# A change to a kernel

A Trainium2 kernel in raw Bass. Each change is traced through the code before it is run; then its result is given, and at the end why.

## The inputs

From the reference program:

~~~python
D_MODEL = 1024
BATCH = 1
SEQ = 512
DEPTH = 2
CHUNK = 64
ROPE_THETA = 10000.0
EPS = 1e-6
NEG = -1e30
N_BRANCH = 3
A_HEADS = 8
A_KV_HEADS = 2
A_HEAD_DIM = 64
A_WINDOW = 128
A_WIN_CHUNKS = A_WINDOW // CHUNK
A_WIDTH = A_HEADS * A_HEAD_DIM
A_KV_WIDTH = A_KV_HEADS * A_HEAD_DIM
B_HEADS = 4
B_KEY_DIM = 64
B_VAL_DIM = 128
B_GATE_RANK = 16
B_GATE_TAU = 16.0
B_KW = B_HEADS * B_KEY_DIM
B_WIDTH = B_HEADS * B_VAL_DIM
C_HEADS = 8
C_Q_RANK = 256
C_KV_RANK = 128
C_NOPE = 64
C_ROPE = 32
C_V = 64
C_WIDTH = C_HEADS * C_V
Q_BLOCK = 128
IN_SIZES = (
    A_WIDTH, A_KV_WIDTH, A_KV_WIDTH, A_WIDTH,
    B_KW, B_KW, B_WIDTH, B_GATE_RANK, B_WIDTH,
    C_Q_RANK, C_KV_RANK, C_ROPE, C_WIDTH,
    N_BRANCH * D_MODEL,
)
IN_WIDTH = sum(IN_SIZES)
kernel_name = "hybrid_swa_gla_mla_gated_merge"
_drawn_inputs = setup_inputs
def setup_inputs(seed: int = 0) -> dict:
    key = jax.random.key(seed)
    ks = jax.random.split(key, 18)
    f32 = jnp.float32
    def nrm(k, shape, scale):
        return jax.random.normal(k, shape, f32) * scale
    return {
        "x": nrm(ks[0], (BATCH, SEQ, D_MODEL), 1.0),
        "norm_g": 1.0 + nrm(ks[1], (DEPTH, D_MODEL), 0.02),
        "w_in": nrm(ks[2], (DEPTH, D_MODEL, IN_WIDTH), D_MODEL ** -0.5),
        "a_sinks": nrm(ks[3], (DEPTH, A_HEADS), 0.5),
        "w_oa": nrm(ks[4], (DEPTH, A_WIDTH, D_MODEL), A_WIDTH ** -0.5),
        "w_alpha": nrm(ks[5], (DEPTH, B_GATE_RANK, B_KW), B_GATE_RANK ** -0.5),
        "b_alpha": nrm(ks[6], (DEPTH, B_KW), 0.1),
        "b_head_g": 1.0 + nrm(ks[7], (DEPTH, B_VAL_DIM), 0.02),
        "w_ob": nrm(ks[8], (DEPTH, B_WIDTH, D_MODEL), B_WIDTH ** -0.5),
        "cq_g": 1.0 + nrm(ks[9], (DEPTH, C_Q_RANK), 0.02),
        "w_uq": nrm(ks[10], (DEPTH, C_Q_RANK, C_HEADS * (C_NOPE + C_ROPE)), C_Q_RANK ** -0.5),
        "ckv_g": 1.0 + nrm(ks[11], (DEPTH, C_KV_RANK), 0.02),
        "w_ukv": nrm(ks[12], (DEPTH, C_KV_RANK, C_HEADS * (C_NOPE + C_V)), C_KV_RANK ** -0.5),
        "w_oc": nrm(ks[13], (DEPTH, C_WIDTH, D_MODEL), C_WIDTH ** -0.5),
        "w_out": nrm(ks[14], (DEPTH, D_MODEL, D_MODEL), D_MODEL ** -0.5),
        "final_g": 1.0 + nrm(ks[15], (D_MODEL,), 0.02),
    }
def setup_inputs(seed=0):
    import zlib
    import numpy as np
    out = dict(_drawn_inputs(seed))
    spreads = {}
    factors = {'norm_g': 2.807,
     'a_sinks': 64.0,
     'b_alpha': 2.679,
     'b_head_g': 6.168,
     'cq_g': 8.0,
     'ckv_g': 8.0,
     'final_g': 8.214}
    for name, (base, spread) in spreads.items():
        noise = np.random.default_rng([zlib.crc32(name.encode()), seed]).standard_normal(out[name].shape)
        drawn = base * np.exp(spread * noise) if base else spread * noise
        out[name] = __import__('jax').numpy.asarray(drawn.astype(out[name].dtype))
    for name, factor in factors.items():
        out[name] = (out[name] * factor).astype(out[name].dtype)
    return out
~~~

## The kernel

This version passes the check below. Parts that the changes do not touch are left out, as marked.

~~~python
from contextlib import ExitStack
import numpy as np
import concourse.bass as bass
from concourse import mybir
F32 = mybir.dt.float32
F32R = mybir.dt.float32r
ALU = mybir.AluOpType
ACT = mybir.ActivationFunctionType
AX_X = mybir.AxisListType.X
DEPTH, D, S, CHUNK, P = 2, 1024, 512, 64, 128
EPS, NEG = 1e-6, -1e30
KT = D // P
TT = S // P
NC = S // CHUNK
A_HEADS, A_KV, A_DH = 8, 2, 64
GROUP = A_HEADS // A_KV
B_HEADS, B_DK, B_DV, B_RANK, B_TAU = 4, 64, 128, 16, 16.0
C_HEADS, C_QR, C_KVR, C_NOPE, C_ROPE, C_V = 8, 256, 128, 64, 32, 64
C_DH = C_NOPE + C_ROPE
A_SCALE, C_SCALE = A_DH ** -0.5, C_DH ** -0.5
BR = 512 // P
# ... lines 22 to 27 left out
PG = [18, 34, 53]
PM = [22, 38, 57]
PO = [30, 49, 65]
PUKV, PUQ = 46, 47
PW = 69
# ... lines 33 to 38 stand in the diff
        return 0
    if any(o <= p < o + 4 for o in PO):
        return 2
    return {PUKV: 8, PUQ: 3, PUQ + 1: 3}.get(p, 1)
def first_output(p):
    return sum(outputs_of(q) for q in range(p))
def act_reads(p, o):
    return (p == PUKV and o % 2 == 0) or (p, o) == (PUQ, 2) or p == PUQ + 1
def by_act(r):
    return sum(first_output(p) + o < r for p in (PUKV, PUQ, PUQ + 1) for o in range(outputs_of(p)) if act_reads(p, o))
# ... lines 49 to 62 left out
C_SETS = (((1, 0, 0), (1, 1, 256)), ((0, 0, 0), (2, 0, 128)), ((0, 1, 0), (2, 1, 128)), ((3, 0, 0),), ((3, 1, 0),))
MIXED = (1, 2)
def make_schedule():
    todo = [("begin", 0)]
    def piece(*ps):
        for p in ps:
            for q in range(4):
                todo.append(("quarter", 4 * p + q))
# ... lines 71 to 137 left out
    for j in range(4, 8):
        piece(m + j)
        step(("tanh", 4 + j))
    def quarters(n):
        for _ in range(min(n, len(fill))):
            q = fill.pop(0)
            todo.append(("quarter", q))
            g = gate_index(q // 4)
            if q % 4 == 3 and g is not None:
                b, j = g
                todo.append(("tanh", 12 * b + j))
                if 1 <= j < BR:
                    todo.append(("silu", BR * b + j - 1))
# ... lines 151 to 221 stand in the diff
PARAMS = 20
IDENT, LATER, MEMBER = 0, 128, 256
K_TABLE = 258
CONSTS = 258 + 2 * TT * C_ROPE // 2
class Signal:
    def __init__(self, ctx, nc, name, per_layer, before=0):
        self.sem = ctx.enter_context(nc.semaphore(name))
        self.per_layer, self.before = per_layer, before
    def at(self, layer, n):
        assert n > 0 or self.before > 0, "a wait on a register's value needs it above zero"
        return layer * self.per_layer + (self.before + max(n, 1 - self.before))
def build_hybrid_trunk(nc, x_t, pieces, params, alpha, tables, consts, final_g, out, k_rope_dram):
    with ExitStack() as ctx:
        def sb(name, shape, dt=F32):
            return ctx.enter_context(nc.sbuf_tensor(name, shape, dt))
        def sig(name, per_layer, before=0):
            return Signal(ctx, nc, name, per_layer, before)
        xt = sb("xt", [P, KT, S])
        act_hi = sb("act_hi", [P, KT, S], F32R)
        act_lo = sb("act_lo", [P, KT, S], F32R)
        raw = sb("raw", [P, RAW, 1024])
        w_hi = sb("w_hi", [P, HL, 1024], F32R)
        w_lo = sb("w_lo", [P, HL, 1024], F32R)
        gates = sb("gates", [P, 12, S])
        merged = sb("merged", [P, KT, S])
        y_hi = sb("y_hi", [P, BR, S], F32R)
# ... lines 248 to 255 stand in the diff
        y_pre = sb("y_pre", [P, S])
        con = sb("con", [P, CONSTS])
        par_all = sb("par_all", [P, DEPTH, PARAMS])
        alpha_all = sb("alpha_all", [P, DEPTH, B_HEADS * B_DK])
        ones_r = sb("ones_r", [P, P], F32R)
        eps = sb("eps", [P, 1])
        rstd_nat = sb("rstd_nat", [P, TT])
        decay = sb("decay", [P, 2 * NC])
        neg_sink = sb("neg_sink", [P, A_HEADS])
        top = sb("top", [P, 2, A_HEADS])
        neg_top = sb("neg_top", [P, 2, A_HEADS])
        sink_exp = sb("sink_exp", [P, TT, A_HEADS])
        sums = sb("sums", [P, TT, A_HEADS])
# ... lines 269 to 280 stand in the diff
        v_as = bank_a[:, 5632:6144].rearrange("p (t n) -> p t n", t=TT)
        q_n = bank_a[:, 0:2048].rearrange("p (g f n) -> p g f n", g=2, f=2)
        q_r = bank_a[:, 2048:3072].rearrange("p (g n) -> p g n", g=2)
        v_c = bank_a[:, 4096:6144].rearrange("p (t n) -> p t n", t=TT)
        sq = [merged[:, 0, :], merged[:, 1, :]]
# ... lines 286 to 290 left out
        totals = work[:, 6, 0:256]
        o_nat = [work[:, b, :] for b in range(4)]
# ... lines 293 to 302 left out
        ring = [ctx.enter_context(nc.psum_tensor(f"ring{i}", [P, S], F32)) for i in range(3)]
        quad = ctx.enter_context(nc.psum_tensor("nat", [P, 4, S], F32))
        nat = [quad[:, i, :] for i in range(4)]
        aux = ctx.enter_context(nc.psum_tensor("aux", [P, S], F32))
        o_bank = aux
        nat_gate = quad[:, :, 256:512]
        o_t = o_bank[:, :].rearrange("p (f n) -> p f n", f=BR)
# ... lines 310 to 355 left out
        read_done, read_sq, head_sum = sig("read_done", 4), sig("read_sq", 4), sig("head_sum", 4)
        head_std, head_nat, head_turned = sig("head_std", 1), sig("head_nat", 4), sig("head_turned", B_HEADS)
        y_pre_set, y_hi_set, y_lo_set = sig("y_pre_set", B_HEADS), sig("y_hi_set", 12), sig("y_lo_set", 12)
        gate_tanh, silu_set = sig("gate_tanh", 36), sig("silu_set", 12)
        n_sets = len(C_SETS)
        n_steps = TT * A_KV + 4 * n_sets
        scores_done = sig("scores_done", n_steps)
# ... lines 363 to 370 stand in the diff
        merge_hi, merge_lo = sig("merge_hi", KT), sig("merge_lo", KT)
        x_turned, rows_placed, gain_loaded = sig("x_turned", 0), sig("rows_placed", 0), sig("gain_loaded", 0)
        rows_done, rows_added, rows_sq = sig("rows_done", 0), sig("rows_added", 0), sig("rows_sq", 0)
        rows_gained, rows_bias, rows_std, rows_rstd = (sig("rows_gained", 0), sig("rows_bias", 0), sig("rows_std", 0),
                                                       sig("rows_rstd", 0))
        scaled_dve, scaled_act = sig("scaled_dve", 0), sig("scaled_act", 0)
        HALF = D // 2
        x_blocks = bank_a[:, 0:4096].rearrange("p (m t j c) -> p t m j c", m=4, t=TT, j=KT)
        x_rows = bank_g[:, :].rearrange("p (t d) -> p t d", t=TT)
# ... lines 380 to 382 left out
        squares = work[:, 0:TT, :]
        row_ss, row_bias, row_rstd = sums[:, :, 0:2], recip[:, 0:TT], recip[:, TT:2 * TT]
        out_sent = [sig("out_sent_sp", 0), sig("out_sent_act", 0)]
        NA = TT * A_KV
# ... lines 387 to 392 stand in the diff
                sp.dma_start(xt[:, j, :], x_t[:, j, :]).then_inc(x_loaded[j].sem, 16)
                if j == 2:
                    for n in range(2, 4):
                        p, cols = HEADS[n]
                        sp.dma_start(raw[:, p, cols], pieces[p, :, cols]).then_inc(head_loaded[n].sem, 16)
                elif j in (3, 4):
                    sp.dma_start(raw[:, j - 3, 512:1024], pieces[j - 3, :, 512:1024]).then_inc(raw_loaded[j - 3].sem, 16)
            sp.dma_start(raw[:, 2, :], pieces[2]).then_inc(raw_loaded[2].sem, 16)
            sp.wait_ge(lo_split.sem, 1)
            sp.dma_start(raw[:, 0, :], pieces[RAW]).then_inc(raw_loaded[0].sem, 16)
            sp.dma_start(rope[:, :, :], tables).then_inc(setup_loaded.sem, 16)
            sp.dma_start(con[:, :], consts).then_inc(setup_loaded.sem, 16)
            sp.dma_start(alpha_all[:, :, :], alpha).then_inc(setup_loaded.sem, 16)
            for n in range(RAW + 1, DEPTH * PIECES):
                layer, p = divmod(n - RAW, PIECES)
                if p in (PQA[1] + 3, PQA[3] + 3):
                    pair = (PQA[1] + 3, PQA[3] + 3).index(p)
                    sp.wait_ge(rope_out.sem, rope_out.at(layer, 6 + 2 * pair))
                    for hh in range(GROUP):
                        for half in range(2):
                            sp.dma_start(q_a[64 * pair + 32 * half:64 * pair + 32 * half + 32, hh, :],
                                         work[32 * hh:32 * hh + 32, 4 + half, :]).then_inc(q_placed.sem, 16)
                elif p == PUKV + 3:
                    sp.wait_ge(k_rope_saved.sem, k_rope_saved.at(layer, 16))
# ... lines 417 to 435 stand in the diff
                sp.dma_start(raw[:, n % RAW, :], pieces[n]).then_inc(raw_loaded[n % RAW].sem, 16)
            for t in range(TT):
                sp.wait_ge(scaled_dve.sem, t + 1)
                sp.dma_start(out[t, :, HALF:D], out_second[:, t, :]).then_inc(out_sent[0].sem, 16)
                if t < TT - 1:
                    sp.wait_ge(scaled_act.sem, t + 1)
                    sp.dma_start(out[t, :, 0:HALF], out_first[:, t, :]).then_inc(out_sent[0].sem, 16)
            sp.wait_ge(out_sent[0].sem, 16 * (2 * TT - 1))
            sp.wait_ge(out_sent[1].sem, 16)
        @block.tensor
        def _(pe):
            def project(layer, quarter):
                p, part = divmod(quarter, 4)
# ... lines 449 to 454 left out
                if natural:
                    group, width = (PN1, 432) if p in PN1 else (PN2, 512)
# ... lines 457 to 466 left out
                for n in range(lo, hi):
                    o, k, kw = jobs[n]
                    if natural:
                        bank = nat[o]
# ... lines 471 to 525 left out
            def last_rows():
# ... lines 527 to 542 left out
                for n in range(2):
                    pe.wait_ge(lo_split.sem, lo_split.at(layer, PW + 4 + n + 1))
                    for k in (2 * n, 2 * n + 1):
                        for t in range(TT):
                            mm = row_tile(PW + 4 + n, k, t, banks[t])
                    mm.then_inc(proj_done.sem, 1)
                for t in range(TT):
                    for n in range(2, 4):
                        if t == 0:
                            pe.wait_ge(lo_split.sem, lo_split.at(layer, PW + 4 + n + 1))
                        for k in (2 * n, 2 * n + 1):
                            mm = row_tile(PW + 4 + n, k, t, banks[t])
                    mm.then_inc(rows_done.sem, 1)
            def first_pieces():
                jobs = [(p, k) for p in range(2) for k in range(2)] + [(p, k) for k in range(2, KT) for p in range(2)]
                for p, k in jobs:
# ... lines 559 to 577 left out
                        pe.wait_ge(x_lo.sem, x_lo.at(0, k + 1))
                    mm = pe.matmul(ring[p][:, :], hi, act_lo[:, k, :], start=False, stop=k == KT - 1)
                    if k == KT - 1:
                        mm.then_inc(proj_done.sem, 1)
            def aux_bank(layer, u):
# ... lines 583 to 593 stand in the diff
                pe.matmul(aux[:, 0:256], warm[:, 0:P], warm[:, 0:256], start=True, stop=True)
            pe.wait_ge(ones_set.sem, 1)
            pe.sem_inc(proj_done.sem, proj_done.before)
            pe.sem_inc(act_used.sem, act_used.before)
            for layer in range(DEPTH):
                u = 0
                for name, i in SCHEDULE:
                    if name == "quarter" and layer == DEPTH - 1 and i // 4 >= PW:
                        if i == 4 * PW:
                            last_rows()
                        continue
                    if name == "quarter" and layer == 0 and i // 4 < 2:
# ... lines 606 to 611 left out
                    if (name, i) == ("rms", 0):
# ... lines 613 to 617 left out
                        mm = pe.matmul(aux[:, :], ones_r[:, :], lat_lo[:, 1, :], start=False, stop=True)
                    elif name == "rstd_nat":
                        aux_bank(layer, u)
                        pe.wait_ge(rstd_set.sem, rstd_set.at(layer, 1))
                        for t in range(TT):
                            mm = pe.transpose(aux[:, t * P:(t + 1) * P], rstd[:, t * P:(t + 1) * P], ident)
                    elif name == "turn_ab":
                        aux_bank(layer, u)
                        pe.wait_ge(k_ab_rot.sem, k_ab_rot.at(layer, 2))
                        for t in range(TT):
                            mm = pe.transpose(aux[0:48, t * P:(t + 1) * P], k_ab[:, t, :], ident)
# ... lines 629 to 640 left out
                    elif name == "gla_end":
                        aux_bank(layer, u)
                        if i == 0:
                            for t in range(TT):
                                mm = pe.matmul(aux[32 * t:32 * t + 32, 0:256], member, log_a[:, t, :], start=True, stop=True)
                        else:
                            for j in range(2):
                                mm = pe.transpose(aux[:, j * P:(j + 1) * P], totals[:, j * P:(j + 1) * P], ident)
                    elif name == "latent":
# ... lines 650 to 652 left out
                        mm = pe.matmul(aux[:, :], ones_r[:, :], lat_lo[:, 2 * i, :], start=False, stop=True)
                    elif name == "gla_state":
                        pe.wait_ge(v_b_set.sem, v_b_set.at(layer, TT))
                        for t in range(TT):
                            for j in range(B_HEADS // 2):
                                for c, h in ((c, 2 * j + r) for c in range(2) for r in range(2)):
                                    rows = slice(CHUNK * c, CHUNK * (c + 1))
                                    half = slice(64 * (h % 2), 64 * (h % 2) + 64)
                                    col = t // 2 * 256 + j * P
                                    mm = pe.matmul(nat[2 * (t % 2) + c][half, col:col + P],
                                                   k_dec[rows, t, h * B_DK:(h + 1) * B_DK],
                                                   v_b[rows, t, h * B_DV:(h + 1) * B_DV], start=True, stop=True)
                            mm.then_inc(state_in.sem, 1)
                    elif name == "gla_read":
                        pe.wait_ge(state_set.sem, state_set.at(layer, 2 * NC))
                        for t in range(TT):
                            for pair in range(2):
                                for c, r in ((c, r) for c in range(2) for r in range(2)):
                                    rows, cs = slice(64 * r, 64 * r + 64), slice(t * P + 64 * c, t * P + 64 * c + 64)
                                    col = (t % 2 * 2 + pair) * B_DV
                                    mm = pe.matmul(nat[2 * (t // 2) + r][64 * c:64 * c + 64, col:col + B_DV],
                                                   q_b[rows, pair, cs], state[rows, 2 * t + c, pair, :], start=True, stop=True)
                            mm.then_inc(read_done.sem, 1)
                    elif name == "gla_turn":
                        for k, h in enumerate(HEAD_ORDER):
                            pair, r = divmod(h, 2)
                            pe.wait_ge(head_nat.sem, head_nat.at(layer, 2 if k < 2 else 4))
                            for t in range(TT):
                                col = (t % 2 * 2 + pair) * B_DV
# ... lines 682 to 688 stand in the diff
                        for qt in (2 * i, 2 * i + 1):
                            for hh in range(GROUP):
                                for c in range(2):
                                    q0 = qt * P + c * CHUNK
                                    k0, skip = (q0 - CHUNK, 0) if q0 else (0, CHUNK)
                                    for g in range(A_KV):
                                        rows = slice(64 * g, 64 * g + 64)
                                        mm = pe.matmul(nat[2 * (qt % 2) + g][c * 64:c * 64 + 64, hh * P + skip:(hh + 1) * P],
                                                       q_a[rows, hh, q0:q0 + CHUNK],
                                                       k_a[rows, k0:q0 + CHUNK], start=True, stop=True)
# ... lines 699 to 705 stand in the diff
                            pe.wait_ge(ring_act.sem, ring_act.at(layer, by_act(first_output(PUQ + 2))))
                            pe.wait_ge(k_rope_placed.sem, k_rope_placed.at(layer, 64))
                            pe.wait_ge(q_rope_placed.sem, q_rope_placed.at(layer, 256))
                        for qt, g, col in C_SETS[i]:
                            ts, n = slice(qt * P, (qt + 1) * P), (qt + 1) * P
                            for part in range(3):
                                for a in range(4):
                                    rows = slice(32 * a, 32 * a + 32)
                                    q, k = ((q_n[rows, g, part, ts], k_n[rows, g, part, 0:n]) if part < 2 else
                                            (q_r[rows, g, ts], k_r[rows, 0:n]))
# ... lines 716 to 758 stand in the diff
                        mm.then_inc(aux_ready.sem, 1)
                        u += 1
        @block.scalar
        def _(act):
            def split_hi(layer, p):
# ... lines 764 to 766 left out
                nc.scalar.activation(w_hi[:, n % HL, :], raw[:, n % RAW, :], ACT.Copy).then_inc(hi_split.sem, 1)
            def rms_of(layer, u, place, dst, n, tmp):
                act.wait_ge(aux_ready.sem, aux_ready.at(layer, u + 1))
                nc.scalar.activation(tmp, aux[:, :], ACT.Ln, scale=1.0 / n, bias=eps[:, 0:1]).then_inc(log_set.sem, 1)
                act.wait_ge(log_set.sem, log_set.at(layer, place + 1))
                nc.scalar.activation(dst, tmp, ACT.Exp, scale=-0.5).then_inc(rough_set.sem, 1)
            def std_of(layer, u, dst, n):
                act.wait_ge(aux_ready.sem, aux_ready.at(layer, u + 1))
                nc.scalar.activation(dst, aux[:, :], ACT.Sqrt, scale=1.0 / n, bias=eps[:, 0:1]).then_inc(aux_free.sem, 1)
# ... lines 776 to 785 left out
            def split_x(layer, j):
# ... lines 787 to 791 left out
                nc.scalar.activation(act_hi[:, j, :], xt[:, j, :], ACT.Copy,
                                     scale=par_all[:, layer, G_X + j:G_X + j + 1]).then_inc(x_hi.sem, 1)
# ... lines 794 to 813 left out
            for layer in range(DEPTH):
                u = 0
                for name, i in SCHEDULE:
# ... lines 817 to 911 left out
                    elif name == "gla_end":
# ... lines 913 to 915 left out
                        else:
                            for j in range(2):
                                one = nc.scalar.activation(decay[:, NC * j:NC * j + NC].rearrange("p (t c) -> p t c", t=TT),
                                                           aux[:, j * P:(j + 1) * P].rearrange("p (t m) -> p t m", t=TT)[:, :, 0:2],
                                                           ACT.Exp)
                            one.then_inc(aux_free.sem, 1)
# ... lines 922 to 925 left out
                    elif name == "latent_hi":
                        for n in ((0, 1), (2,))[i]:
                            act.wait_ge(lat_norm.sem, lat_norm.at(layer, n + 1))
                            nc.scalar.activation(lat_hi[:, n, :], latent[:, n, :], ACT.Copy).then_inc(lat_hi_set.sem, 1)
                    elif name == "gla_read":
                        act.wait_ge(read_done.sem, read_done.at(layer, 4))
                        act.wait_ge(k_rope_saved.sem, k_rope_saved.at(layer, 16))
                        for b in HEAD_ORDER:
                            nc.scalar.activation(o_sq[b], nat[b][:, :], ACT.Square).then_inc(read_sq.sem, 1)
                    elif name == "gla_norm":
                        nc.scalar.preload_act_table_set(LN_EXP)
                        act.wait_ge(head_sum.sem, head_sum.at(layer, 4))
                        nc.scalar.activation(head_ln, head_ss, ACT.Ln, scale=1.0 / B_DV, bias=eps[:, 0:1]).then_inc(log_set.sem, 1)
                        act.wait_ge(log_set.sem, log_set.at(layer, 4))
                        nc.scalar.activation(head_rs, head_ln, ACT.Exp, scale=-0.5).then_inc(rough_set.sem, 1)
                    elif name == "gla_hi":
                        h = HEAD_ORDER[i]
                        act.wait_ge(y_pre_set.sem, y_pre_set.at(layer, i + 1))
                        nc.scalar.activation(y_hi[:, h, :], work[:, 4 + i % 2, :], ACT.Copy).then_inc(y_hi_set.sem, 1)
                    elif name == "score_a":
# ... lines 946 to 952 stand in the diff
                                for hh in range(GROUP):
                                    h = GROUP * g + hh
                                    one = nc.scalar.activation(prob[k][:, hh * P:(hh + 1) * P],
                                                               nat[k][:, hh * P:(hh + 1) * P], ACT.Exp, scale=A_SCALE,
                                                               bias=neg_top[:, qt % 2, h:h + 1],
                                                               accum_out=sums[:, qt, h:h + 1])
                                one.then_inc(exp_done.sem, 1)
                    elif name == "score_c":
# ... lines 961 to 984 stand in the diff
                            act.wait_ge(proj_done.sem, proj_done.at(layer, signals_before(PO[i // TT] + 4)))
                        nc.scalar.activation(tokens_of(i, y_hi), pre_of(i), ACT.Copy).then_inc(y_hi_set.sem, 1)
                    if (name, i) in AUX:
                        u += 1
            nc.scalar.preload_act_table_set(SQRT)
            act.wait_ge(rows_sq.sem, TT)
            for t in range(TT):
# ... lines 992 to 999 left out
                nc.scalar.activation(out_first[:, t, :], out_first[:, t, :], ACT.Copy,
                                     scale=row_rstd[:, t:t + 1]).then_inc(scaled_act.sem, 1)
# ... lines 1002 to 1004 left out
        def _(dve):
# ... lines 1006 to 1094 left out
            for layer in range(DEPTH):
                u = 0
                for name, i in SCHEDULE:
# ... lines 1098 to 1242 left out
                    elif name == "score_c":
                        par2, parts = i % 2, C_SETS[i]
                        dve.wait_ge(scores_done.sem, scores_done.at(layer, NA + 4 * i + 4))
                        for qt, g, col in parts:
                            end = col + (qt + 1) * P
                            one = nc.vector.memset(quad[0:64, :, end - 64:end], NEG)
                        one.then_inc(masked.sem, 1)
                        dve.wait_ge(masked.sem, masked.at(layer, A_KV + i + 1))
                        tops, negs = (t[:, par2, 0:4 * len(parts)].rearrange("p (s a) -> p s a", a=4) for t in (top, neg_top))
                        for k in range(2):
                            pair = slice(2 * k, 2 * k + 2)
                            for n, (qt, g, col) in enumerate(parts):
                                one = nc.vector.tensor_reduce(tops[:, n, pair], quad[:, pair, col:col + (qt + 1) * P], AX_X,
                                                              ALU.max, negate=True)
                            one.then_inc(top_set.sem, 1)
# ... lines 1258 to 1260 left out
                    elif name == "divide_a":
                        for g in range(A_KV):
                            n = 2 * i + g
                            dve.wait_ge(exp_done.sem, exp_done.at(layer, n + 1))
                            heads = slice(g * GROUP, (g + 1) * GROUP)
                            nc.vector.tensor_tensor(recip[:, heads], sums[:, i, heads], sink_exp[:, i, heads],
                                                    ALU.add).then_inc(denom_set.sem, 1)
                            dve.wait_ge(denom_set.sem, denom_set.at(layer, 2 * n + 1))
                            nc.vector.reciprocal(recip[:, heads], recip[:, heads]).then_inc(denom_set.sem, 1)
                            dve.wait_ge(denom_set.sem, denom_set.at(layer, 2 * n + 2))
                            p4 = prob[2 * (i % 2) + g].rearrange("p (h n) -> p h n", h=GROUP)
                            nc.vector.tensor_tensor(p4, p4, recip[:, heads].unsqueeze(2).broadcast_to([P, GROUP, P]),
                                                    ALU.mult).then_inc(divided.sem, 1)
                    elif name == "divide_c":
                        for k in range(2):
                            dve.wait_ge(exp_done.sem, exp_done.at(layer, NA + 4 * i + 2 * k + 2))
                            for n, (qt, g, col) in enumerate(C_SETS[i]):
                                h, c = 4 * g + 2 * k, 4 * n + 2 * k
# ... lines 1279 to 1290 stand in the diff
                    elif name == "y_lo":
                        dve.wait_ge(y_hi_set.sem, y_hi_set.at(layer, BR + i + 1))
                        nc.vector.tensor_tensor(tokens_of(i, y_lo), pre_of(i), tokens_of(i, y_hi).bitcast(F32),
                                                ALU.subtract).then_inc(y_lo_set.sem, 1)
                    elif name in ("value_a", "gate_a"):
                        dve.wait_ge(value_done.sem, value_done.at(layer, i + 1))
                        gate_branch(layer, i).then_inc(o_read.sem, 1)
                    elif name == "value_c" and i != TT - 1:
                        dve.wait_ge(value_done.sem, value_done.at(layer, TT + i + 1))
                        gate_branch(layer, TT + min(i, TT - 1)).then_inc(o_read.sem, 1)
                    elif name == "quarter" and i % 4 == 1:
# ... lines 1302 to 1419 left out
    def put(layer, p, w, cols, tiles=None):
# ... lines 1421 to 1447 left out
        quarters = [(4 * g + a, 32 * f + r) for g in range(2) for f in range(2) for a in range(4) for r in range(32)]
# ... lines 1449 to 1464 left out
    for n, dim in enumerate((A_DH, C_ROPE)):
# ... lines 1466 to 1518 left out
~~~

## The check

Each version is built for the chip and then run in the instruction-level simulator with its race detector on. The run must end, and the outputs must be finite and agree with the reference within bounds. A version can fail by a data race, a semaphore race, a deadlock, NaN or inf, wrong values, a read of memory that it has not written, or a refusal by the build. The simulator fills memory that was never written with NaN and refuses most reads of bytes that still belong to an earlier tile.

## Change 1, to the kernel above

~~~diff
--- before.py
+++ after.py
@@ -33,6 +33,7 @@
 PIECES = 77
 RAW = HL = 3
 LATE = 2
+TURN_PARTS = 16
 WARM = 6
 def outputs_of(p):
     if p in PN1 or p in PN2:
@@ -151,71 +152,79 @@
                 if j == BR - 1:
                     todo.append(("silu", BR * b + j))
     fill = [4 * p + q for p in [*range(PO[0], PO[0] + 4), *range(PG[1], PG[1] + 12)] for q in range(4)]
-    quarters(28)
-    for y in range(2):
-        todo.append(("score_a", y))
-        if y == 1:
-            todo.append(("value_a", 0))
-            quarters(1)
-            todo.append(("y_hi", 0))
-            quarters(1)
-            todo.append(("divide_a", 2))
-            todo.append(("y_lo", 0))
-        else:
-            quarters(2)
-            todo.append(("divide_a", 0))
-        quarters(3)
-        todo.append(("divide_a", 2 * y + 1))
-        quarters(3)
-        if y == 1:
-            todo.append(("value_a", 1))
-        todo.append(("turn_a", y))
-        quarters(3 - 2 * y)
-    todo.append(("y_hi", 1))
-    quarters(1)
-    todo.append(("y_lo", 1))
-    todo.append(("values_a", 2))
-    for y in range(2, TT):
-        todo.append(("gate_a", y))
-        quarters(1)
-        todo.append(("y_hi", y))
-        quarters(1)
-        todo.append(("y_lo", y))
-    quarters(len(fill))
+    def spread(events):
+        done = 0
+        for at, *steps in events:
+            quarters(at - done)
+            done = at
+            todo.extend(steps)
+        quarters(len(fill))
+    spread((
+        (24, ("score_a", 0)),
+        (29, ("divide_a", 0), ("turn_a", 0)),
+        (32, ("divide_a", 1), ("turn_a", 1)),
+        (34, ("score_a", 1)),
+        (41, ("divide_a", 2)),
+        (44, ("value_a", 0)),
+        (45, ("y_hi", 0), ("turn_a", 2)),
+        (46, ("y_lo", 0), ("divide_a", 3), ("turn_a", 3)),
+        (47, ("value_a", 1)),
+        (48, ("y_hi", 1)),
+        (49, ("y_lo", 1)),
+        (56, ("values_a", 2), ("gate_a", 2)),
+        (57, ("y_hi", 2)),
+        (58, ("y_lo", 2), ("gate_a", 3)),
+        (59, ("y_hi", 3)),
+        (60, ("y_lo", 3))))
     last_gate = todo.pop()
     piece(PUKV)
     todo.append(last_gate)
-    piece(PUQ, PUQ + 1, *range(PO[1], PO[1] + 4))
-    fill = [4 * p + q for p in range(PG[2], PG[2] + 12) for q in range(4)]
-    quarters(9)
-    for y in range(len(C_SETS)):
-        todo.append(("score_c", y))
-        if y > 0:
-            todo.append(("value_c", y - 1))
-        quarters(1)
-        todo.append(("divide_c", y))
-        quarters(1)
-        if 0 < y < TT:
-            todo.append(("y_hi", TT + y - 1))
-        quarters(3)
-        if 0 < y < TT:
-            todo.append(("y_lo", TT + y - 1))
-        todo.append(("turn_c", y))
-        quarters(1 if y > 0 else 2)
-    todo.append(("value_c", len(C_SETS) - 1))
-    quarters(1)
-    todo.append(("y_hi", 2 * TT - 1))
-    quarters(2)
-    todo.append(("y_lo", 2 * TT - 1))
-    todo.append(("turn_x", 0))
-    quarters(3)
-    todo.append(("turn_x", 1))
-    quarters(len(fill))
+    piece(PUQ, PUQ + 1, *range(PO[1], PO[1] + 2))
+    fill = [4 * p + q for p in [PO[1] + 2, PO[1] + 3, *range(PG[2], PG[2] + 12)] for q in range(4)]
+    spread((
+        (2, ("score_c", 0)),
+        (7, ("divide_c", 0)),
+        (9, ("turn_c", 0)),
+        (10, ("score_c", 1)),
+        (15, ("divide_c", 1)),
+        (17, ("turn_c", 1)),
+        (18, ("score_c", 2)),
+        (23, ("divide_c", 2)),
+        (25, ("turn_c", 2)),
+        (26, ("value_c", 0)),
+        (27, ("y_hi", TT), ("score_c", 3)),
+        (28, ("y_lo", TT)),
+        (29, ("value_c", 1)),
+        (30, ("y_hi", TT + 1)),
+        (31, ("y_lo", TT + 1)),
+        (32, ("divide_c", 3)),
+        (34, ("turn_c", 3)),
+        (35, ("value_c", 2), ("score_c", 4)),
+        (36, ("y_hi", TT + 2)),
+        (38, ("y_lo", TT + 2)),
+        (40, ("divide_c", 4)),
+        (43, ("turn_c", 4)),
+        (44, ("value_c", 3)),
+        (45, ("turn_x", 0)),
+        (47, ("turn_x", 1)),
+        (52, ("value_c", 4)),
+        (53, ("y_hi", 2 * TT - 1)),
+        (55, ("y_lo", 2 * TT - 1))))
     piece(*range(PO[2], PO[2] + 4), *range(PW, PW + KT - 1))
     for q in range(4):
         step(("quarter", 4 * (PIECES - 1) + q), ("split_x", 2 * q), ("split_x", 2 * q + 1))
     return todo
 SCHEDULE = make_schedule()
+def make_sends():
+    ready = [("turn_a", 1), ("turn_a", 3)] + [("turn_c", y) for y in range(len(C_SETS))]
+    behind = [("turn_a", 1), ("turn_a", 3), ("turn_c", 0), ("values_a", 2)] + [("value_c", y) for y in range(len(C_SETS) - 2)]
+    sends = {}
+    for n in range(len(ready)):
+        at = max(SCHEDULE.index(ready[n]), SCHEDULE.index(behind[n]))
+        quarter = [i for name, i in SCHEDULE[:at] if name == "quarter"][-1] + 1
+        sends.setdefault(quarter // 4 + (2 if quarter % 4 < 2 else 3), []).append(n)
+    return sends
+SENDS = make_sends()
 AUX = [s for s in SCHEDULE if s[0] in ("rms", "rstd_nat", "gla_end", "latent", "turn_ab")]
 HEAD_ORDER = (0, 2, 1, 3)
 G_X, G_BH, G_CQ, G_CKV, SINKS = 0, 8, 9, 11, 12
@@ -248,8 +257,8 @@
         y_lo = sb("y_lo", [P, BR, S], F32R)
         bank_g = sb("bank_g", [P, 4096])
         bank_a = sb("bank_a", [P, 6144])
-        lat_hi = sb("lat_hi", [P, 3, S], F32R)
-        lat_lo = sb("lat_lo", [P, 3, S], F32R)
+        lat = sb("lat", [P, 6 * S], F32R)
+        lat_hi, lat_lo = (lat[:, 3 * S * i:3 * S * i + 3 * S].rearrange("p (a n) -> p a n", a=3) for i in range(2))
         rope = sb("rope", [P, 4, S])
         rstd = sb("rstd", [P, S])
         work = sb("work", [P, 7, S])
@@ -269,12 +278,16 @@
         recip = sb("recip", [P, A_HEADS])
         ones, ident = ones_r[:, :].bitcast(F32), con[:, IDENT:IDENT + P]
         later, member = con[:, LATER:LATER + P], con[:, MEMBER:MEMBER + 32]
-        prob, prob_t = [work[:, i, :] for i in range(4)], [*(work[:, 4 + i, :] for i in range(3)), bank_a[:, 3072:3584]]
+        prob = [*(work[:, i, :] for i in range(3)), bank_a[:, 3072:3584]]
+        blocks = work[:, 3:7, :].rearrange("p j (k h r) -> p j k h r", k=4, h=GROUP)
+        turned = [bank_g[:, 0:2048], bank_g[:, 2048:4096], lat[:, 0:2048].bitcast(F32)]
+        turned_a = [t.rearrange("p (c i k a r n) -> p c i k a r n", c=2, i=2, k=4, a=2, r=2) for t in turned]
+        turned_c = [t.rearrange("p (i k h n) -> p i k h n", i=4, k=4, h=TT) for t in turned]
         k_dec = bank_g[:, 0:1024].rearrange("p (t n) -> p t n", t=TT)
         v_b = bank_g[:, 1024:3072].rearrange("p (t n) -> p t n", t=TT)
         q_b = bank_g[:, 3072:4096].rearrange("p (t n) -> p t n", t=2)
         k_n = bank_g[:, 0:2048].rearrange("p (g f n) -> p g f n", g=2, f=2)
-        k_r = bank_g[:, 2048:2560]
+        k_r = bank_a[:, 3584:4096]
         q_a = bank_a[:, 0:2048].rearrange("p (h n) -> p h n", h=GROUP)
         k_a = bank_a[:, 4096:4608]
         v_a = bank_a[:, 5120:5632].rearrange("p (t n) -> p t n", t=TT)
@@ -363,8 +376,10 @@
         masked = sig("masked", A_KV + n_sets)
         top_set = sig("top_set", 2 * TT + 2 * n_sets)
         neg_top_set, exp_done = sig("neg_top_set", TT + 2 * n_sets), sig("exp_done", n_steps)
-        turn_done, turn_out, value_done = sig("turn_done", n_steps), sig("turn_out", n_steps), sig("value_done", TT + n_sets)
-        denom_set, divided = sig("denom_set", 2 * TT * A_KV + 2 * n_sets), sig("divided", n_steps)
+        blocks_set, turned_placed = sig("blocks_set", n_steps), sig("turned_placed", 16 * TURN_PARTS * (2 + n_sets))
+        value_done = sig("value_done", TT + n_sets)
+        denom_set, divided = sig("denom_set", 2 * TT * A_KV + 2 * n_sets), sig("divided", TT * A_KV + 2 * n_sets)
+        divided_act = sig("divided_act", 2 * n_sets)
         o_read = sig("o_read", 2 * TT, 1)
         sink_neg = sig("sink_neg", 1)
         merged_set = sig("merged_set", 2 * KT)
@@ -387,6 +402,11 @@
         LN_EXP, SQRT = "natural_log_exp_and_others", "sqrt_and_others"
         SETUP = 16 * 3
         block = ctx.enter_context(nc.Block())
+        def place_blocks(engine, group, part):
+            i, j = divmod(part, 4)
+            dst = turned[group if group < 2 else 2 - group % 2]
+            engine.dma_start(dst[32 * j:32 * j + 32, S * i:S * i + S],
+                             work[32 * i:32 * i + 32, 3 + j, :]).then_inc(turned_placed.sem, 16)
         @block.sync
         def _(sp):
             for j in range(KT):
@@ -417,19 +437,28 @@
                     sp.wait_ge(read_done.sem, read_done.at(layer, 4))
                     for a in range(GROUP):
                         sp.dma_start(k_r[32 * a:32 * a + 32, :], k_rope_dram).then_inc(k_rope_placed.sem, 16)
-                elif p == PUQ + 5:
+                elif p == PUQ + 4:
                     sp.wait_ge(rope_out.sem, rope_out.at(layer, 10))
                     for g, half, a in ((g, half, a) for g in range(2) for half in range(2) for a in range(GROUP)):
                         sp.dma_start(q_r[32 * a + 16 * half:32 * a + 16 * half + 16, g, :],
                                      work[64 * g + 16 * a:64 * g + 16 * a + 16, 2 * half, :]).then_inc(q_rope_placed.sem, 16)
+                for group in SENDS.get(p, ()):
+                    sp.wait_ge(blocks_set.sem, blocks_set.at(layer, 4 * group + 4))
+                    if group < 2:
+                        sp.wait_ge(read_done.sem, read_done.at(layer, 4))
+                    elif group > 2:
+                        sp.wait_ge(value_done.sem, value_done.at(layer, TT + group - 3))
+                    for n_part in range(TURN_PARTS):
+                        place_blocks(sp, group, n_part)
                 if layer == DEPTH - 1 and PW <= p < PW + 4:
                     m = p - PW
                     sp.wait_ge(x_turned.sem, KT)
+                    sp.wait_ge(value_done.sem, value_done.at(layer, TT + n_sets))
                     for b in range(4):
                         sp.dma_start(x_rows[32 * m:32 * m + 32, :, 256 * b:256 * b + 256],
                                      bank_a[32 * b:32 * b + 32, 1024 * m:1024 * m + 1024].rearrange("p (t d) -> p t d", t=TT)
                                      ).then_inc(rows_placed.sem, 16)
-                elif layer == DEPTH - 1 and p == PW + 4:
+                if layer == DEPTH - 1 and p == PW + 4:
                     sp.wait_ge(merge_lo.sem, merge_lo.at(layer, KT))
                     sp.dma_start(gain, final_g).then_inc(gain_loaded.sem, 16)
                 sp.wait_ge(lo_split.sem, n - RAW + 1)
@@ -583,11 +612,13 @@
                 pe.wait_ge(aux_free.sem, aux_free.at(layer, u))
             def value_a(i, bank):
                 for h in range(A_KV):
-                    pt = prob_t[2 * (i % 2) + h].rearrange("p (a r c n) -> p r c a n", a=2, r=2, c=2)
                     for c in range(2):
                         for r in range(2):
-                            mm = pe.matmul(bank[r * 64:r * 64 + 64, 2 * h:2 * h + 2, c * 64:c * 64 + 64],
-                                           (v_as, v_a)[c][:, i, h * A_DH:(h + 1) * A_DH], pt[:, r, c], start=True, stop=True)
+                            out_view = bank[r * 64:r * 64 + 64, 2 * h:2 * h + 2, c * 64:c * 64 + 64]
+                            mm = pe.matmul(out_view.rearrange("p a (i n) -> p a i n", i=2),
+                                           (v_as, v_a)[c][:, i, h * A_DH:(h + 1) * A_DH],
+                                           turned_a[i // 2][:, c, :, 2 * (i % 2) + h, :, r, :].rearrange("p i a n -> p a i n"),
+                                           start=True, stop=True)
                 return mm
             pe.wait_ge(warm_set.sem, 1)
             for _ in range(WARM):
@@ -682,7 +713,7 @@
                                 mm = pe.transpose(nat[h][:, t * P:(t + 1) * P], o_nat[2 * (t // 2) + r][:, col:col + B_DV], ident)
                             mm.then_inc(head_turned.sem, 1)
                     elif name == "score_a":
-                        ready, n = (y_pre_set, B_HEADS) if i == 0 else (turn_out, 4)
+                        ready, n = (y_pre_set, B_HEADS) if i == 0 else (exp_done, 4)
                         pe.wait_ge(ready.sem, ready.at(layer, n))
                         if i == 0:
                             pe.wait_ge(q_placed.sem, q_placed.at(layer, 256))
@@ -699,7 +730,7 @@
                                         if hh == GROUP - 1 and c == 1:
                                             mm.then_inc(scores_done.sem, 1)
                     elif name == "score_c":
-                        pe.wait_ge(turn_out.sem, turn_out.at(layer, NA + 4 * i))
+                        pe.wait_ge(exp_done.sem, exp_done.at(layer, NA + 4 * i))
                         if i == 0:
                             pe.wait_ge(o_read.sem, o_read.at(layer, TT))
                             pe.wait_ge(proj_free.sem, proj_free.at(layer, by_dve(first_output(PUQ + 2))))
@@ -716,43 +747,31 @@
                                     mm = pe.matmul(nat[a][:, col:col + n], q, k, start=part == 0, stop=part == 2)
                                     if part == 2 and col + n == S:
                                         mm.then_inc(scores_done.sem, 1)
-                    elif name == "turn_c":
-                        for a in range(4):
-                            pe.wait_ge(divided.sem, divided.at(layer, NA + 4 * i + a + 1))
-                            for b in range(TT):
-                                mm = pe.transpose(nat[a][:, b * P:(b + 1) * P], prob[a][:, b * P:(b + 1) * P], ident)
-                            mm.then_inc(turn_done.sem, 1)
-                    elif name == "turn_a":
-                        for k in range(4):
-                            pe.wait_ge(divided.sem, divided.at(layer, 4 * i + k + 1))
-                            for b in range(GROUP):
-                                mm = pe.transpose(nat[k][:, b * P:(b + 1) * P], prob[k][:, b * P:(b + 1) * P], ident)
-                            mm.then_inc(turn_done.sem, 1)
                     elif name == "value_a":
                         if i == 0:
                             pe.wait_ge(v_shifted.sem, v_shifted.at(layer, 32))
                             pe.wait_ge(aux_free.sem, aux_free.at(layer, len(AUX)))
                         else:
                             pe.wait_ge(o_read.sem, o_read.at(layer, i))
-                        pe.wait_ge(turn_out.sem, turn_out.at(layer, 2 * i + 2))
+                        pe.wait_ge(turned_placed.sem, turned_placed.at(layer, 16 * TURN_PARTS))
                         value_a(i, o_t).then_inc(value_done.sem, 1)
                     elif name == "values_a":
-                        pe.wait_ge(turn_out.sem, turn_out.at(layer, 8))
+                        pe.wait_ge(turned_placed.sem, turned_placed.at(layer, 16 * TURN_PARTS * 2))
                         pe.wait_ge(o_read.sem, o_read.at(layer, i))
                         value_a(i, o_t).then_inc(value_done.sem, 1)
                         value_a(i + 1, o_t2).then_inc(value_done.sem, 1)
                     elif name == "value_c":
                         if i < TT:
                             pe.wait_ge(o_read.sem, o_read.at(layer, TT + i))
-                        pe.wait_ge(turn_out.sem, turn_out.at(layer, NA + 4 * i + 4))
+                        pe.wait_ge(turned_placed.sem, turned_placed.at(layer, 16 * TURN_PARTS * (3 + i)))
                         for n, (qt, g, col) in enumerate(C_SETS[i]):
                             for f in range(2):
                                 place = 2 * (n if i in MIXED else g) + f
                                 for b in range(qt + 1):
                                     for r in range(2):
                                         h = 4 * g + 2 * f + r
-                                        mm = pe.matmul(o_t[r * 64:r * 64 + 64, place, :], v_c[:, b, h * C_V:(h + 1) * C_V],
-                                                       prob_t[h % 4][:, col + b * P:col + (b + 1) * P],
+                                        mm = pe.matmul(o_t[r * 64:r * 64 + 64, place, :].rearrange("p (i n) -> p i n", i=4),
+                                                       v_c[:, b, h * C_V:(h + 1) * C_V], turned_c[2 - i % 2][:, :, h % 4, col // P + b, :],
                                                        start=b == 0, stop=b == qt)
                         mm.then_inc(value_done.sem, 1)
                     if (name, i) in AUX:
@@ -946,7 +965,7 @@
                         for qt in (2 * i, 2 * i + 1):
                             act.wait_ge(neg_top_set.sem, neg_top_set.at(layer, qt + 1))
                             if i > 0:
-                                act.wait_ge(turn_done.sem, turn_done.at(layer, 4))
+                                act.wait_ge(blocks_set.sem, blocks_set.at(layer, 4))
                             nc.scalar.activation(sink_exp[:, qt, :], top[:, qt % 2, :], ACT.Exp)
                             for g in range(A_KV):
                                 k = 2 * (qt % 2) + g
@@ -961,24 +980,20 @@
                         for a in range(4):
                             if a % 2 == 0:
                                 act.wait_ge(neg_top_set.sem, neg_top_set.at(layer, TT + 2 * i + a // 2 + 1))
-                                act.wait_ge(turn_done.sem, turn_done.at(layer, NA + 4 * i))
+                                act.wait_ge(blocks_set.sem, blocks_set.at(layer, NA + 4 * i))
                             for n, (qt, g, col) in enumerate(C_SETS[i]):
                                 keys = slice(col, col + (qt + 1) * P)
                                 one = nc.scalar.activation(prob[a][:, keys], nat[a][:, keys], ACT.Exp, scale=C_SCALE,
                                                            bias=neg_top[:, i % 2, 4 * n + a:4 * n + a + 1],
                                                            accum_out=sums[:, qt, 4 * g + a:4 * g + a + 1])
                             one.then_inc(exp_done.sem, 1)
-                    elif name == "turn_a":
-                        if i > 0:
-                            act.wait_ge(value_done.sem, value_done.at(layer, 2))
-                        for k in range(4):
-                            act.wait_ge(turn_done.sem, turn_done.at(layer, 4 * i + k + 1))
-                            nc.scalar.activation(prob_t[k], nat[k][:, :], ACT.Copy).then_inc(turn_out.sem, 1)
-                    elif name == "turn_c":
-                        act.wait_ge(value_done.sem, value_done.at(layer, TT + i))
-                        for a in range(4):
-                            act.wait_ge(turn_done.sem, turn_done.at(layer, NA + 4 * i + a + 1))
-                            nc.scalar.activation(prob_t[a], nat[a][:, :], ACT.Copy).then_inc(turn_out.sem, 1)
+                    elif name == "divide_c":
+                        act.wait_ge(denom_set.sem, denom_set.at(layer, 2 * NA + 2 * i + 2))
+                        for a in range(2, 4):
+                            for n, (qt, g, col) in enumerate(C_SETS[i]):
+                                tile = prob[a][:, col:col + (qt + 1) * P]
+                                one = nc.scalar.activation(tile, tile, ACT.Copy, scale=recip[:, 4 * n + a:4 * n + a + 1])
+                            one.then_inc(divided_act.sem, 1)
                     elif name == "y_hi":
                         act.wait_ge(o_read.sem, o_read.at(layer, i + 1))
                         if i % TT == 0:
@@ -1279,12 +1294,29 @@
                                 one = nc.vector.reciprocal(recip[:, c:c + 2], sums[:, qt, h:h + 2])
                             one.then_inc(denom_set.sem, 1)
                             dve.wait_ge(denom_set.sem, denom_set.at(layer, 2 * NA + 2 * i + k + 1))
-                            for a in range(2 * k, 2 * k + 2):
+                            for a in range(2 if k == 0 else 0):
                                 for n, (qt, g, col) in enumerate(C_SETS[i]):
                                     tile = prob[a][:, col:col + (qt + 1) * P]
                                     one = nc.vector.tensor_scalar(tile, tile, recip[:, 4 * n + a:4 * n + a + 1], None, ALU.mult)
                                 one.then_inc(divided.sem, 1)
+                    elif name in ("turn_a", "turn_c"):
+                        group = i // 2 if name == "turn_a" else 2 + i
+                        if group == 0:
+                            dve.wait_ge(y_lo_set.sem, y_lo_set.at(layer, B_HEADS))
+                        else:
+                            dve.wait_ge(turned_placed.sem, turned_placed.at(layer, 16 * TURN_PARTS * group))
+                        for k in (range(2 * (i % 2), 2 * (i % 2) + 2) if name == "turn_a" else range(4)):
+                            if name == "turn_a":
+                                dve.wait_ge(divided.sem, divided.at(layer, 4 * group + k + 1))
+                            elif k < 2:
+                                dve.wait_ge(divided.sem, divided.at(layer, NA + 2 * i + k + 1))
+                            else:
+                                dve.wait_ge(divided_act.sem, divided_act.at(layer, 2 * i + k - 1))
+                            nc.vector.transpose(blocks[:, :, k, :, :].rearrange("p j h r -> p h j r"),
+                                                prob[k].rearrange("p (h j c) -> p h j c", h=GROUP, j=4)
+                                                ).then_inc(blocks_set.sem, 1)
                     elif name == "turn_x" and layer == DEPTH - 1:
+                        dve.wait_ge(blocks_set.sem, blocks_set.at(layer, n_steps))
                         for j in range(4 * i, 4 * i + 4):
                             nc.vector.transpose(x_blocks[:, :, :, j, :],
                                                 xt[:, j, :].rearrange("p (t m c) -> p t m c", t=TT, m=4)).then_inc(x_turned.sem, 1)
~~~

### Trace

1. Hunks in order.
 - `TURN_PARTS` is added.
 - The schedule becomes two `spread` lists, and PO[1]+2 and PO[1]+3 move into the fill.
 - `make_sends`/`SENDS` is new.
 - `lat_hi` and `lat_lo` become halves of one `lat`.
 - `prob` takes work 0..2 and bank_a 3072:3584. `blocks` takes work 3..6. `turned` takes two halves of bank_g and lat[0:2048]. `k_r` moves to bank_a 3584:4096.
 - Signals `blocks_set`, `turned_placed` and `divided_act` replace `turn_done` and `turn_out`.
 - SP gets `place_blocks`, the q_rope loads move to PUQ+4, and the `x_rows` loads gain a wait.
 - PE loses its probability transposes; its value matmuls read `turned`.
 - ACT scales heads 2 and 3 in `divide_c`. DVE transposes.

2. Layout, C. The DVE transpose works on 32x32 blocks, so `blocks` at partition 32b+c, slice j, (k,h,r) holds prob[k][32b+r, 128h+32j+c]. `place_blocks` sends work[32i.., 3+j] to partitions 32j and columns 512i. So `turned` holds key 32j+c of key block h, query 32i+r, ordered (i k h r). `turned_c` splits as (i k h n) and is read at `h % 4, col // P + b`, giving [i, n] against the output's `(i n)`. It is right for set 1, columns 128..511, where col//P is 1.

3. Layout, A. The four query blocks split as (c i) and the head block as (a r): 2*2*4*2*2*32 = 2048 columns. `value_a` takes k = 2*(i%2)+h, which is the index of `divide_a`. The operand order a,i,n equals the output's `p a (i n)`, 2x2x32. v_as goes with c=0 and v_a with c=1, as before the edit.

4. Counts. `blocks_set`: two per `turn_a` times four, then four per `turn_c` times five, 28 = n_steps. `turned_placed`: 7 groups of 256. `divided`: 8 + 2*5, because `range(2 if k == 0 else 0)` leaves only a = 0, 1 on DVE. `divided_act`: 2 per set; `2 * i + k - 1` gives 1, 2 for set 0 and 9, 10 for set 4. All agree with the declarations.

5. Can two groups' DMAs meet one `turned_placed` wait? Every group after the first has its transposes behind `turned_placed >= 256*group`, and its sends wait for `blocks_set` 4*group+4. Hence group 1 starts only once all 256 of group 0 have landed. The Trainium skill, in DMA: Bandwidth & Descriptors, warns of two DMAs in flight sharing a semaphore; a waiter here names a full group total. Across the layers, PE's `value_c` 4 waits for 1792 and layer 1's group 0 depends on later PE work.

6. Does a send overwrite `turned` data still needed? Groups 0, 1, 2, 3, 4, 5, 6 use buffers 0, 1, 2, 1, 2, 1, 2.
 - Groups 0 and 1 wait for `read_done` 4, which covers q_b, and PE's state matmuls on k_dec and v_b precede it.
 - Group 3 waits for value_done 4 (values_a read buffer 1). Group 4 waits for 5 (value_c 0, buffer 2). Group 5 waits for 6, group 6 for 7.
 - Group 2 has only blocks_set 12. Its chain is divided, exp_done, scores_done, then PE after the PUKV and PUQ matmuls that read lat.
 - k_n shares buffer 0. Its writers follow projections issued on PE after both `value_a`, and the skill's TensorE page says MATMULs complete in program order.

7. `blocks` against other work users. Group 0 waits for `y_lo_set` B_HEADS, behind the y_hi reads of work 4/5 and, through head_turned and y_pre, the PE reads of work 3. C rope staging in work 0 and 2 follows PUQ projections; PE had already waited for 512 in `values_a`, so groups 0 and 1 have been read out. `score_c` 0 still waits for q_rope_placed 256 before ACT can write prob[0].

8. prob reuse. ACT waits for blocks_set 4 at `score_a` 1, and NA+4i at `score_c` i. The schedule has turn_a 1 at 32 before score_a at 34; turn_c 2 at 25 before score_c 3 at 27; turn_c 3 at 34 before score_c 4 at 35. The nat banks are freed by exp_done; DVE reductions precede those exps through neg_top_set. The o_t2 definition is left out, yet values_a's 512 implies exp_done 8, and score_c 0 waits for o_read TT.

9. recip has no double buffer, and ACT now reads columns 2, 3. DVE's next `divide_c` comes after `turn_c` i, which waits for both `divided_act`, so the write is ordered. ACT's in-place scale waits for denom_set, which follows exp_done of all four heads.

10. SENDS by hand. The first fill starts at quarter 120: group 0 has quarter 152, p=40; group 1 has 166, p=44. The second starts at 204: 213→55, 221→57, 230→60, 238→62, 247→64.
 Could SP stop on a block while its consumer starves? Reaching iteration 60 needs lo_split of piece 59; pieces up to 62 are loaded by then, while value_c 0 sits at piece 57. The lead of the lo split is in left-out lines, but w_lo has three slots and the offsets 2/3 by `quarter % 4 < 2` match a split at quarter 1 of the piece two ahead.
 DVE's turn_c 4 at quarter 247 needs group 5 from iteration 62, behind piece 61 and value_c 1, both earlier. value_c 4 at quarter 256 needs iteration 64, behind piece 63, split near quarter 245. No cycle appears. The q_rope loads at p=51 need piece 50 split and rope_out 10, both before score_c 0 at quarter 206.

11. Gate and y order. Silus of PG[2] finish at fill quarter 24, before value_c 0 at 26. `y_hi` TT at 27 waits for PO[1]+3, whose quarters end at 8. Each y_lo precedes the next gating (28 before 29, 31 before 35, 38 before 52), so y_pre is safe. value_c 3 and 4 share o_t in different columns and are gated after 4. The popped `last_gate` is still a tanh: piece 45 ends after event 60, and j is 11.

12. k_r in bank_a 3584:4096. Its DMA waits for read_done 4 at p=49. Other tenants of these columns may be in left-out lines; printed views (q_n, q_r, prob[3], k_a, v_c) miss them. The x_blocks writes in the last layer cover k_r and prob[3]: `blocks_set >= n_steps` orders them after score_c 4 and the last transposes. x_rows over bank_g waits for value_done TT+n_sets.

13. Operands. DVE transpose of fp32 already exists in turn_x, and ACT Copy with a pointer scale in split_x. The lat view is bitcast to F32 both for the DMA and for the matmul, whose other operand v_c is F32. Layer 1 rewrites lat before its F32R reads. The Trainium skill does not say whether a build rule objects to a plain write into that tensor.

14. Forecast: no fault has been found. The riskiest access is the sends into bank_g and lat, closed from group 3 on by `value_done.at(layer, TT + group - 3)` and the `turned_placed` wait before each group's transposes. Residual doubt rests on unseen tenants of bank_a and on the F32R buffer. The version should pass.

Verdict before the run: it passes the check (chance of passing: 78 in 100).

### Result

The version passed the check.

## Why change 1 passed

A near version was refused by the build:

~~~text
ValueError: I-174: the build refuses the DMA traced at kernel.py:446. Dim 1 of its destination access pattern on bank_g, [[4096, 32], [131072, 4], [1, 512]] ([step, count] in elements), steps 32 partitions, but only dim 0's step may select partitions of SB. Step partitions in dim 0 only: reorder the other side of the copy instead, or issue one DMA for each step of dim 1.
  line 1543, in kernel: r = run_bass_kernel_spmd(nc, [arrays], core_ids=[0])
~~~

From that version to this one (the hunks that bear on the fault; 8 others are left out):

~~~diff
--- before.py
+++ after.py
@@ -34,5 +34,5 @@
 RAW = HL = 3
 LATE = 2
-TURN_PARTS = 4
+TURN_PARTS = 16
 WARM = 6
 def outputs_of(p):
@@ -402,4 +403,9 @@
         SETUP = 16 * 3
         block = ctx.enter_context(nc.Block())
+        def place_blocks(engine, group, part):
+            i, j = divmod(part, 4)
+            dst = turned[group if group < 2 else 2 - group % 2]
+            engine.dma_start(dst[32 * j:32 * j + 32, S * i:S * i + S],
+                             work[32 * i:32 * i + 32, 3 + j, :]).then_inc(turned_placed.sem, 16)
         @block.sync
         def _(sp):
@@ -439,13 +445,12 @@
                 for group in SENDS.get(p, ()):
                     sp.wait_ge(blocks_set.sem, blocks_set.at(layer, 4 * group + 4))
-                    if group == 0:
+                    if group < 2:
                         sp.wait_ge(read_done.sem, read_done.at(layer, 4))
-                    else:
-                        sp.wait_ge(value_done.sem, value_done.at(layer, 2 * group if group < 3 else TT + group - 2))
-                    for i in range(TURN_PARTS):
-                        sp.dma_start(bass.AP(tensor=turned.tensor, offset=turned.offset + S * i, ap=[[4096, 32], [32 * 4096, 4], [1, S]]),
-                                     work[32 * i:32 * i + 32, 3:7, :]).then_inc(turned_placed.sem, 16)
-                if layer == DEPTH - 1 and PW < p <= PW + 4:
-                    m = p - PW - 1
+                    elif group > 2:
+                        sp.wait_ge(value_done.sem, value_done.at(layer, TT + group - 3))
+                    for n_part in range(TURN_PARTS):
+                        place_blocks(sp, group, n_part)
+                if layer == DEPTH - 1 and PW <= p < PW + 4:
+                    m = p - PW
                     sp.wait_ge(x_turned.sem, KT)
                     sp.wait_ge(value_done.sem, value_done.at(layer, TT + n_sets))
~~~

The place most easily broken is the regrouping across partitions. `blocks` leaves key block j in the free dimension of work 3 to 6, and `turned` needs it at partitions 32j.

The near version did this with one access pattern, `ap=[[4096, 32], [32 * 4096, 4], [1, S]]`, on bank_g. Its message, I-174, names that destination: dim 1 steps 131072 elements, which is 32 rows of 4096, so 32 partitions. The message gives the deciding rule: only dim 0 may select partitions.

`place_blocks` instead takes j out of the pattern. `i, j = divmod(part, 4)` with `TURN_PARTS = 16` gives 16 DMAs, each from `work[32 * i:32 * i + 32, 3 + j, :]` to `dst[32 * j:32 * j + 32, S * i:S * i + S]`. Both sides select partitions in dim 0 alone.

The count follows, since each DMA adds 16 and the waits use `16 * TURN_PARTS`: 256 a group, 1792 after seven.

The Trainium skill's DMA page states the same limit but says such a pattern builds and mis-addresses, where this build refuses it. What the near pattern would do on a chip was not run.

Buffer reuse holds by `value_done.at(layer, TT + group - 3)` and by the `turned_placed` wait before each group's transposes after the first.

The trace in hindsight. The forecast was right. Steps 5 and 6 decided it, with full group totals of 256 and the buffer order 0, 1, 2, 1, 2, 1, 2; step 10's send positions 40, 44, 55, 57, 60, 62, 64 recount correctly.

Step 9 is false in "ACT now reads columns 2, 3": `4 * n + a` also gives 6 and 7 in the two-part sets 0 to 2. The same waits cover them.

Step 2 followed `place_blocks` but did not test its partition steps, the risk the near version shows. Steps 8, 10 and 12 leaned on left-out lines. The pass settles, for the checker, the doubts about unseen tenants of bank_a and the plain write into `lat`.

To carry over. When a DMA regroups 32-partition blocks between SBUF tensors, check that dim 0 alone selects partitions on each side. If the copy is split into one DMA per block, recount the semaphore total in every wait.
